# A change to a kernel

A Trainium2 kernel in Tile. Each change is traced through the code before it is run; then its result is given, and at the end why.

## The inputs

From the reference program:

~~~python
D_MODEL = 2048
BATCH = 1
SEQ = 256
DEPTH = 1
A_HEADS = 8
A_HEAD_DIM = 128
A_WIDTH = A_HEADS * A_HEAD_DIM
MOBA_BLOCK = 256
MOBA_TOPK = 3
MOBA_Q_CHUNK = 16
ROPE_THETA = 500000.0
ROPE_DIM = A_HEAD_DIM // 4
R_HEADS = 8
R_KEY_DIM = 128
R_VAL_DIM = 128
R_KWIDTH = R_HEADS * R_KEY_DIM
R_VWIDTH = R_HEADS * R_VAL_DIM
R_CHUNK = 64
N_BRANCH = 2
D_FF = 4 * D_MODEL
D_IN = 3 * A_WIDTH + 2 * R_KWIDTH + 2 * R_VWIDTH + N_BRANCH * D_MODEL
EPS = 1e-6
kernel_name = "hybrid_moba_hgrn2_gated_merge_block"
_drawn_inputs = setup_inputs
def setup_inputs(seed: int = 0) -> dict:
    key = jax.random.key(seed)
    ks = jax.random.split(key, 16)
    f32 = jnp.float32
    def nrm(k, shape, fan_in):
        return jax.random.normal(k, shape, f32) * (fan_in ** -0.5)
    def gain(k, shape):
        return 1.0 + 0.02 * jax.random.normal(k, shape, f32)
    return {
        "x": jax.random.normal(ks[0], (BATCH, SEQ, D_MODEL), f32),
        "w_in": nrm(ks[1], (DEPTH, D_MODEL, D_IN), D_MODEL),
        "b_gate": 0.02 * jax.random.normal(ks[2], (DEPTH, N_BRANCH, D_MODEL), f32),
        "attn_norm_g": gain(ks[3], (DEPTH, D_MODEL)),
        "q_norm_g": gain(ks[4], (DEPTH, A_HEAD_DIM)),
        "k_norm_g": gain(ks[5], (DEPTH, A_HEAD_DIM)),
        "hgrn_lb_logits": 0.5 * jax.random.normal(ks[6], (DEPTH + 1, R_KWIDTH), f32),
        "hgrn_out_norm_g": gain(ks[7], (DEPTH, R_VAL_DIM)),
        "w_up_a": nrm(ks[8], (DEPTH, A_WIDTH, D_MODEL), A_WIDTH),
        "w_up_r": nrm(ks[9], (DEPTH, R_VWIDTH, D_MODEL), R_VWIDTH),
        "w_out": nrm(ks[10], (DEPTH, D_MODEL, D_MODEL), D_MODEL),
        "mlp_norm_g": gain(ks[11], (DEPTH, D_MODEL)),
        "w_mlp1": nrm(ks[12], (DEPTH, D_MODEL, D_FF), D_MODEL),
        "w_mlp2": nrm(ks[13], (DEPTH, D_FF, D_MODEL), D_FF),
    }
def setup_inputs(seed=0):
    import zlib
    import numpy as np
    out = dict(_drawn_inputs(seed))
    spreads = {}
    factors = {'b_gate': 8.0,
     'attn_norm_g': 7.369,
     'q_norm_g': 8.0,
     'k_norm_g': 8.0,
     'hgrn_lb_logits': 2.976,
     'hgrn_out_norm_g': 31.956,
     'mlp_norm_g': 9.127}
    for name, (base, spread) in spreads.items():
        noise = np.random.default_rng([zlib.crc32(name.encode()), seed]).standard_normal(out[name].shape)
        drawn = base * np.exp(spread * noise) if base else spread * noise
        out[name] = jnp.asarray(drawn.astype(out[name].dtype))
    for name, factor in factors.items():
        out[name] = (out[name] * factor).astype(out[name].dtype)
    return out
~~~

## The kernel

This version passes the check below.

~~~python
from contextlib import ExitStack
import numpy as np
import concourse.bass as bass
import concourse.tile as tile
from concourse import mybir
from concourse._compat import with_exitstack
F32 = mybir.dt.float32
F32R = mybir.dt.float32r
I32 = mybir.dt.int32
AF = mybir.ActivationFunctionType
OP = mybir.AluOpType
AX = mybir.AxisListType
P = 128
T = 256
D = 2048
KD = D // P
NH = 8
FF = 8192
EPS = 1e-6
NEG = -1e30
UW = 2048
LEVELS = 8
WARM = 8
@with_exitstack
def layer_kernel(ctx: ExitStack, tc: tile.TileContext, xT, vecs, wv, wm, wg, wu, wo, w1, w2, cf, cm, out):
    nc = tc.nc
    cp = ctx.enter_context(tc.tile_pool(name="const", bufs=1))
    wp = ctx.enter_context(tc.tile_pool(name="weights", bufs=3))
    catp = ctx.enter_context(tc.tile_pool(name="cat", bufs=1))
    gp = ctx.enter_context(tc.tile_pool(name="gen", bufs=20))
    sp = ctx.enter_context(tc.tile_pool(name="small", bufs=3))
    pm = ctx.enter_context(tc.tile_pool(name="pmain", bufs=4, space=bass.MemoryType.PSUM))
    pp = ctx.enter_context(tc.tile_pool(name="pside", bufs=4, space=bass.MemoryType.PSUM))
    cnt = [0]
    def uid(s):
        cnt[0] += 1
        return f"{s}_{cnt[0]}"
    def g4(s, shape=(P, 1024), dt=F32):
        return gp.tile(list(shape), dt, tag="g", name=uid(s))
    def s1(s, dt=F32, n=256):
        return sp.tile([P, n], dt, tag=f"s{n}", name=uid(s), bufs=6 if n == 256 else 3)
    def bank(s, pool=pp):
        return pool.tile([P, 512], F32, tag="b", name=uid(s))
    units = []
    for u in range(16):
        units.append(wv[u])
    for u in range(40):
        units.append(wm[u])
    for u in range(16):
        units.append(wg[u])
    for u in range(16):
        units += [wm[40 + u], wu[u]]
    for u in range(16):
        units.append(wo[u])
    for p in range(2):
        for u in range(32):
            units.append(w1[32 * p + u])
        for u in range(32):
            units.append(w2[32 * p + u])
    split = {}
    raws = {}
    def pieces(u):
        n = 4 if u < 2 else 2 if u < 6 else 1
        w = UW // n
        return [slice(i * w, (i + 1) * w) for i in range(n)]
    def load(u):
        if u >= len(units) or u in raws:
            return
        raws[u] = wp.tile([P, UW], F32, tag="raw", name=f"raw{u}")
        for s in pieces(u):
            if u < 4:
                load_x(u, s)
            nc.sync.dma_start(raws[u][:, s], units[u][:, s])
    xr = []
    def load_x(c, s):
        if s.start == 0:
            xr.append(g4("xr", (P, 4, T)))
        if s.start % 1024 == 0:
            k = slice(s.start // 512, s.start // 512 + 2)
            nc.sync.dma_start(xr[c][:, k, :], xT[c][:, k, :])
    def cut(u):
        if u >= len(units):
            return
        hi = wp.tile([P, UW], F32R, tag="hi", name=f"hi{u}")
        lo = wp.tile([P, UW], F32R, tag="lo", name=f"lo{u}")
        raw = raws[u]
        for s in pieces(u):
            if u < 4:
                parts_of_x(range(4 * u + s.start // 512, 4 * u + s.stop // 512))
            nc.scalar.activation(hi[:, s], raw[:, s], AF.Copy)
            nc.vector.tensor_sub(lo[:, s], raw[:, s], hi[:, s].bitcast(F32))
        split[u] = (hi, lo)
    AHEAD = 2
    done = [0]
    def unit():
        u = done[0]
        done[0] += 1
        load(u + AHEAD)
        cut(u + AHEAD)
        return split.pop(u)
    side = []
    budget = [0.0]
    def step(allow=2.8):
        budget[0] = min(allow, budget[0] + allow)
        for s in list(side[:2]):
            if budget[0] <= 0:
                break
            c = next(s, None)
            if c is None:
                side.remove(s)
            else:
                budget[0] -= c
    def drain():
        while side:
            for s in list(side):
                if next(s, None) is None:
                    side.remove(s)
    NV = 16 + 16 + 32 + 3 + 16
    vt = cp.tile([P, NV], F32, name="vt")
    nc.scalar.dma_start(vt, vecs)
    warm = gp.tile([P, 512], F32R, tag="g", name="warm")
    nc.vector.memset(warm.bitcast(F32), 0.0)
    pwarm = bank("pwarm")
    for i in range(WARM):
        nc.tensor.matmul(pwarm, warm[:, :P], warm, start=True, stop=True)
    first = cp.tile([P, 1], F32, name="first")
    nc.scalar.activation(first, warm[:, :1].bitcast(F32), AF.Copy)
    for u in range(3):
        load(u)
    cft = cp.tile([P, 128 + 256], F32, name="cft")
    rope = cp.tile([32, 512], F32, name="rope")
    cmt = cp.tile([P, 128 + 5 * 64], I32, name="cmt")
    def load_consts():
        nc.sync.dma_start(cft, cf[:, :384])
        nc.sync.dma_start(rope, cf[:32, 384:896])
        nc.sync.dma_start(cmt, cm)
    ident = cft[:, :128]
    cmask = cft[:, 128:384]
    g_in = vt[:, 0:16]
    g_mlp = vt[:, 16:32]
    b_gate = vt[:, 32:64].rearrange("p (a k) -> p a k", a=2)
    g_q, g_k, g_o = (vt[:, 64 + i : 65 + i] for i in range(3))
    lbl = vt[:, 67:83].rearrange("p (a h) -> p a h", a=2)
    ones_r = cp.tile([P, P], F32R, name="ones_r")
    nc.vector.memset(ones_r.bitcast(F32), 1.0)
    ones = cp.tile([P, P], F32, name="ones")
    nc.vector.memset(ones, 1.0)
    eps_t = cp.tile([P, 1], F32, name="eps_t")
    nc.vector.memset(eps_t, EPS)
    lsc_t = cp.tile([P, 1], F32, name="lsc_t")
    nc.vector.memset(lsc_t, float(-0.5 * np.log(128.0)))
    xcat = catp.tile([P, KD, 512], F32R, tag="cat", name="xcat")
    def parts_of_x(ks):
        for k in ks:
            src = xr[k // 4][:, k % 4, :]
            nc.scalar.activation(xcat[:, k, :T], src, AF.Copy, scale=g_in[:, k : k + 1])
            nc.vector.scalar_tensor_tensor(
                xcat[:, k, T:], src, g_in[:, k : k + 1], xcat[:, k, :T].bitcast(F32), op0=OP.mult, op1=OP.subtract
            )
    for u in range(2):
        cut(u)
    def rms_rows(ps, dst, n):
        nc.scalar.activation(dst, ps, AF.Sqrt, scale=1.0 / n, bias=eps_t)
        nc.vector.reciprocal(dst, dst)
    rstd = cp.tile([P, T], F32, name="rstd")
    rcol = cp.tile([P, 2], F32, name="rcol")
    lb = cp.tile([P, 2, NH], F32, name="lb")
    def prepare():
        acc = g4("acc", (P, 4, T))
        for c in range(4):
            if c == 0:
                nc.scalar.activation(acc, xr[0], AF.Square)
            else:
                sq = g4("xsq", (P, 4, T))
                nc.scalar.activation(sq, xr[c], AF.Square)
                nc.vector.tensor_add(acc, acc, sq)
            if c % 2:
                yield 1.2 * c
        ssum = cp.tile([P, T], F32, name="ssum")
        nc.vector.tensor_reduce(ssum, acc.rearrange("p k t -> p t k"), axis=AX.X, op=OP.add)
        yield 1.2
        ps = bank("ps_ss")
        for t in range(2):
            nc.tensor.matmul(ps[:, t : t + 1], ssum[:, t * P : (t + 1) * P], ones[:, :1], start=True, stop=True)
        rms_rows(ps[:, :2], rcol, D)
        ps = bank("ps_ss")
        nc.tensor.matmul(ps[:, :T], ones, ssum, start=True, stop=True)
        rms_rows(ps[:, :T], rstd, D)
        yield 2.2
        lbm = cp.tile([P, NH], F32, name="lbm")
        lbe = cp.tile([P, 2, NH], F32, name="lbe")
        nc.vector.tensor_max(lbm, lbl[:, 0, :], lbl[:, 1, :])
        for i in range(2):
            nc.vector.tensor_sub(lbe[:, i, :], lbl[:, i, :], lbm)
        nc.scalar.activation(lbe, lbe, AF.Exp)
        nc.vector.tensor_add(lbm, lbe[:, 0, :], lbe[:, 1, :])
        nc.vector.reciprocal(lbm, lbm)
        nc.vector.tensor_mul(lb[:, 0, :], lbe[:, 0, :], lbm)
        nc.vector.tensor_scalar(lb[:, 1, :], lb[:, 0, :], -1.0, 1.0, op0=OP.mult, op1=OP.add)
        yield 1.0
    vv, ii = [[g4(n, (P, 1024)) for _ in range(2)] for n in ("v", "i")]
    def leave(c, pst):
        for t in range(2):
            dst = (vv if c < 2 else ii)[t][:, (c % 2) * 512 : (c % 2 + 1) * 512]
            nc.scalar.activation(dst, pst[t], AF.Copy, scale=rcol[:, t : t + 1])
    full = []
    for c in range(4):
        pst = [bank(f"pv{t}", pm) for t in range(2)]
        for q in range(4):
            hi, lo = unit()
            hi, lo = (x.rearrange("p (k f) -> p k f", k=4) for x in (hi, lo))
            for k in range(4):
                kk = 4 * q + k
                for t in range(2):
                    xh = xcat[:, kk, t * P : (t + 1) * P]
                    xl = xcat[:, kk, T + t * P : T + (t + 1) * P]
                    nc.tensor.matmul(pst[t], xh, hi[:, k, :], start=(kk == 0), stop=False)
                    nc.tensor.matmul(pst[t], xh, lo[:, k, :], start=False, stop=False)
                    nc.tensor.matmul(pst[t], xl, hi[:, k, :], start=False, stop=(kk == KD - 1))
            if c == 0 and q == 3:
                load_consts()
                side.append(prepare())
            step(3.6)
            if q == 3 and full:
                leave(*full.pop())
        full.append((c, pst))
    leave(*full.pop())
    def ws(parts, pst=None):
        pst = pst if pst is not None else bank("pw", pm)
        n = len(parts)
        for i, (h, l, cat) in enumerate(parts):
            if i == 0:
                nc.tensor.matmul(pst, h, cat, start=True, stop=False)
            nc.tensor.matmul(pst[:, T:], l, cat[:, :T], start=False, stop=False)
            if i > 0:
                nc.tensor.matmul(pst, h, cat, start=False, stop=(i == n - 1))
        return pst
    def unit_parts(hi, lo, cats, off=0):
        return [
            (hi[:, off + k * P : off + (k + 1) * P], lo[:, off + k * P : off + (k + 1) * P], c)
            for k, c in enumerate(cats)
        ]
    def summed(pst, dst):
        c = s1("cross")
        nc.scalar.activation(c, pst[:, T:], AF.Copy)
        nc.vector.tensor_add(dst, pst[:, :T], c)
    xcats = [xcat[:, k, :] for k in range(KD)]
    def project(dst):
        pst = ws(unit_parts(*unit(), xcats))
        s = s1("s")
        summed(pst, s)
        nc.vector.tensor_mul(dst, s, rstd)
    def to_parts(dst, src, lo_engine=None):
        nc.scalar.activation(dst[0], src, AF.Copy)
        nc.vector.tensor_sub(dst[1], src, dst[0].bitcast(F32))
    orc = [None] * NH
    oac = [None] * NH
    ro = [None] * 2
    def recur(g, q, f):
        sg = g4("rsg", (P, 4, T))
        nc.scalar.activation(sg, q, AF.Sigmoid)
        nc.scalar.activation(f, f, AF.Sigmoid)
        nc.vector.tensor_mul(q, q, sg)
        yield 1.2
        for h in range(4):
            hh = 4 * g + h
            nc.vector.tensor_scalar(
                f[:, h, :], f[:, h, :], lb[:, 1, hh : hh + 1], lb[:, 0, hh : hh + 1], op0=OP.mult, op1=OP.add
            )
        ks = g4("rks", (P, 4, T))
        nc.vector.tensor_scalar(ks, f, -1.0, 1.0, op0=OP.mult, op1=OP.add)
        sd = g4("rsd", (P, 8, P))
        nc.gpsimd.memset(sd, 0.0)
        yield 1.5
        for b in range(2):
            pd = bank("pd")
            for i in range(4):
                h, t = divmod(4 * b + i, 2)
                c = slice(t * P, (t + 1) * P)
                nc.tensor.matmul(pd[:, i * P : (i + 1) * P], ks[:, h, c], q[:, h, c], start=True, stop=True)
            nc.vector.copy_predicated(
                sd[:, 4 * b : 4 * b + 4, :],
                cmt[:, None, :128].to_broadcast([P, 4, P]),
                pd.rearrange("p (a t) -> p a t", a=4),
            )
        qp = g4("rqp", (P, 4, T))
        nc.vector.tensor_mul(qp, q, f)
        yield 2.3
        sx = g4("rsx", (P, 4, P))
        tot = f.rearrange("p h t -> p (h t)")
        for lv in range(LEVELS):
            h2 = 1 << lv
            nb = P // (2 * h2)
            pd = bank("pd")
            if lv < 7:
                for h in range(4):
                    for t in range(2):
                        i = 2 * h + t
                        if lv < 5:
                            c = slice(t * P, (t + 1) * P)
                            rhs = qp[:, h, c].rearrange("p (n a j) -> p n a j", a=2, j=h2)[:, :, 1, :]
                            nc.tensor.matmul(
                                pd[:, i * 64 : (i + 1) * 64].rearrange("p (n j) -> p n j", j=h2),
                                ks[:, h, c], rhs, start=True, stop=True,
                            )
                            continue
                        for n in range(nb):
                            at = n * 2 * h2
                            c = t * P + at
                            nc.tensor.matmul(
                                pd[at : at + h2, i * h2 : (i + 1) * h2],
                                ks[:, h, c : c + h2], qp[:, h, c + h2 : c + 2 * h2], start=True, stop=True,
                            )
                if lv < 5:
                    mk = cmt[:, 128 + 64 * lv : 192 + 64 * lv].rearrange("p (n j) -> p n j", j=h2)
                    dst = sd.rearrange("p i (n a j) -> p i n a j", a=2, j=h2)[:, :, :, 1, :]
                    nc.vector.copy_predicated(
                        dst,
                        mk[:, None, :, :].to_broadcast([P, 8, nb, h2]),
                        pd.rearrange("p (i n j) -> p i n j", i=8, j=h2),
                    )
                else:
                    for n in range(nb):
                        at = n * 2 * h2
                        nc.scalar.activation(
                            sd[at : at + h2, :, at + h2 : at + 2 * h2],
                            pd[at : at + h2, : 8 * h2].rearrange("p (i j) -> p i j", i=8), AF.Copy,
                        )
                kv = ks.rearrange("p h (n a j) -> p (h n) a j", a=2, j=h2)
                qv = qp.rearrange("p h (n a j) -> p (h n) a j", a=2, j=h2)
                tv = tot.rearrange("p (n a) -> p n a", a=2)
                n = kv.shape[1]
                nc.vector.tensor_mul(kv[:, :, 0, :], kv[:, :, 0, :], tv[:, :, 1:2].to_broadcast([P, n, h2]))
                nc.vector.tensor_mul(qv[:, :, 1, :], qv[:, :, 1, :], tv[:, :, 0:1].to_broadcast([P, n, h2]))
                nt = sp.tile([P, n], F32, tag="tot" if n > 256 else "tots", name=uid("tot"), bufs=2)
                nc.vector.tensor_mul(nt, tv[:, :, 0], tv[:, :, 1])
                tot = nt
                yield 2.2
            else:
                for h in range(4):
                    nc.tensor.matmul(
                        pd[:, h * P : (h + 1) * P], ks[:, h, :P], qp[:, h, P:], start=True, stop=True
                    )
                nc.scalar.activation(sx, pd.rearrange("p (h t) -> p h t", h=4), AF.Copy)
                yield 0.1
        o = g4("ro", (P, 4, T))
        for b in range(2):
            po = bank("po")
            for j in range(2):
                h = 2 * b + j
                hc = slice((4 * g + h) * P, (4 * g + h + 1) * P)
                nc.tensor.matmul(po[:, j * T : j * T + P], ii[0][:, hc], sd[:, 2 * h, :], start=True, stop=True)
                nc.tensor.matmul(po[:, j * T + P : (j + 1) * T], ii[0][:, hc], sx[:, h, :], start=True, stop=False)
                nc.tensor.matmul(
                    po[:, j * T + P : (j + 1) * T], ii[1][:, hc], sd[:, 2 * h + 1, :], start=False, stop=True
                )
            nc.scalar.activation(o[:, 2 * b : 2 * b + 2, :], po.rearrange("p (h t) -> p h t", h=2), AF.Copy)
        ro[g] = o
        yield 0.1
    def head_rms(x, log_scale=0.0):
        sq = g4("sq", (P, 4, T))
        nc.scalar.activation(sq, x, AF.Square)
        yield 0.1
        sh = g4("sqh", (P, 4, T), F32R)
        nc.scalar.activation(sh, sq, AF.Copy)
        sl = g4("sql", (P, 4, T), F32R)
        nc.vector.tensor_sub(sl, sq, sh.bitcast(F32))
        yield 1.2
        for b in range(2):
            pb = bank("pb")
            hs = slice(2 * b, 2 * b + 2)
            nc.tensor.matmul(pb, ones_r, sh[:, hs, :], start=True, stop=False)
            nc.tensor.matmul(pb, ones_r, sl[:, hs, :], start=False, stop=True)
            nc.scalar.activation(
                sq[:, hs, :], pb.rearrange("p (h t) -> p h t", h=2), AF.Ln, scale=1.0 / P, bias=eps_t
            )
        nc.scalar.activation(sq, sq, AF.Exp, scale=-0.5, bias=log_scale)
        yield 0.1
        return sq
    def recur_out(g, sg):
        o = ro[g]
        rs = yield from head_rms(o)
        nc.vector.scalar_tensor_tensor(o, o, g_o, rs, op0=OP.mult, op1=OP.mult)
        nc.vector.tensor_mul(o, o, sg)
        yield 2.3
        for b in range(2):
            oc = g4("orc", (P, 2, 512), F32R)
            to_parts((oc[:, :, :T], oc[:, :, T:]), o[:, 2 * b : 2 * b + 2, :])
            for j in range(2):
                orc[4 * g + 2 * b + j] = oc[:, j, :]
        yield 1.2
    shuf = [(i + 16) % 32 for i in range(32)]
    def rotate(x):
        r = gp.tile([32, 4, T], F32, tag="g", name=uid("rot"))
        nc.vector.stream_shuffle(r, x[:32], shuf)
        nc.vector.tensor_mul(x[:32], x[:32], rope[:, None, :T].to_broadcast([32, 4, T]))
        yield 2.3
        nc.vector.tensor_mul(r, r, rope[:, None, T:].to_broadcast([32, 4, T]))
        nc.vector.tensor_add(x[:32], x[:32], r)
        yield 2.3
    def attend(g, q, k):
        rq = yield from head_rms(q, lsc_t)
        nc.vector.scalar_tensor_tensor(q, q, g_q, rq, op0=OP.mult, op1=OP.mult)
        yield 1.2
        yield from rotate(q)
        rk = yield from head_rms(k)
        nc.vector.scalar_tensor_tensor(k, k, g_k, rk, op0=OP.mult, op1=OP.mult)
        yield 1.2
        yield from rotate(k)
        nmx = sp.tile([P, 8], F32, tag="c8", name=uid("nmx"), bufs=8)
        sm = sp.tile([P, 8], F32, tag="c8", name=uid("sm"), bufs=8)
        pt = []
        l0 = g4("l0", (P, 4, P))
        l1 = g4("l1", (P, 4, T))
        for t, l in ((0, l0), (1, l1)):
            w = (t + 1) * P
            mk = cmask[:, T - w :]
            per = 512 // w
            for b in range(4 // per):
                pl = bank("pl")
                for j in range(per):
                    h = b * per + j
                    nc.tensor.matmul(
                        pl[:, j * w : (j + 1) * w], q[:, h, t * P : (t + 1) * P], k[:, h, :w], start=True, stop=True
                    )
                nc.vector.tensor_add(
                    l[:, b * per : (b + 1) * per, :],
                    pl.rearrange("p (h s) -> p h s", h=per),
                    mk[:, None, :].to_broadcast([P, per, w]),
                )
            c = slice(4 * t, 4 * t + 4)
            nc.vector.tensor_reduce(nmx[:, c], l, axis=AX.X, op=OP.max, negate=True)
            for h in range(4):
                i = 4 * t + h
                nc.scalar.activation(
                    l[:, h, :], l[:, h, :], AF.Exp, bias=nmx[:, i : i + 1], accum_out=sm[:, i : i + 1]
                )
            yield 1.5 * (t + 1)
            nc.vector.reciprocal(sm[:, c], sm[:, c])
            nc.vector.tensor_mul(l, l, sm[:, c][:, :, None].to_broadcast([P, 4, w]))
            yield 0.6 * (t + 1) + 0.2
            for s in range(t + 1):
                ptr = bank("ptr")
                for h in range(4):
                    nc.tensor.transpose(ptr[:, h * P : (h + 1) * P], l[:, h, s * P : (s + 1) * P], ident)
                d = g4("pt", (P, 4, P))
                nc.scalar.activation(d, ptr.rearrange("p (h t) -> p h t", h=4), AF.Copy)
                pt.append(d)
            yield 0.1
        for b in range(2):
            po = bank("po")
            for j in range(2):
                h = 2 * b + j
                hc = slice((4 * g + h) * P, (4 * g + h + 1) * P)
                nc.tensor.matmul(po[:, j * T : j * T + P], vv[0][:, hc], pt[0][:, h, :], start=True, stop=True)
                nc.tensor.matmul(po[:, j * T + P : (j + 1) * T], vv[0][:, hc], pt[1][:, h, :], start=True, stop=False)
                nc.tensor.matmul(po[:, j * T + P : (j + 1) * T], vv[1][:, hc], pt[2][:, h, :], start=False, stop=True)
            oc = g4("oac", (P, 2, 512), F32R)
            to_parts((oc[:, :, :T], oc[:, :, T:]), po.rearrange("p (h t) -> p h t", h=2))
            for j in range(2):
                oac[4 * g + 2 * b + j] = oc[:, j, :]
        yield 1.2
    for g in range(2):
        q = g4("rq", (P, 4, T))
        f = g4("rf", (P, 4, T))
        for d in (q, f):
            for h in range(4):
                project(d[:, h, :])
                step()
        side.append(recur(g, q, f))
    for g in range(2):
        sg = g4("sgr", (P, 4, T))
        for h in range(4):
            project(sg[:, h, :])
            step()
        nc.scalar.activation(sg, sg, AF.Sigmoid)
        side.append(recur_out(g, sg))
    for g in range(2):
        q = g4("aq", (P, 4, T))
        k = g4("ak", (P, 4, T))
        for d in (q, k):
            for h in range(4):
                project(d[:, h, :])
                step()
        side.append(attend(g, q, k))
    ga = []
    for j in range(KD):
        if j % 4 == 0:
            gt = g4("ga", (P, 4, T))
        project(gt[:, j % 4, :])
        ga.append(gt[:, j % 4, :])
        step()
    drain()
    mcat = []
    for j in range(KD):
        gr = s1("gr")
        project(gr)
        sig = nc.scalar.activation(gr, gr, AF.Sigmoid, bias=b_gate[:, 1, j : j + 1])
        with tc.issue_after(sig.ins):
            nc.scalar.activation(ga[j], ga[j], AF.Sigmoid, bias=b_gate[:, 0, j : j + 1])
        hi, lo = unit()
        pr = ws(unit_parts(hi, lo, orc, 1024))
        pa = ws(unit_parts(hi, lo, oac, 0))
        r = s1("r")
        summed(pr, r)
        nc.vector.tensor_mul(r, r, gr)
        a = s1("a")
        summed(pa, a)
        nc.vector.tensor_mul(a, a, ga[j])
        nc.vector.tensor_add(a, a, r)
        if j % 2 == 0:
            mt = g4("mcat", (P, 2, 512), F32R)
        to_parts((mt[:, j % 2, :T], mt[:, j % 2, T:]), a)
        mcat.append(mt[:, j % 2, :])
    x2 = []
    for c in range(4):
        t = g4("x2", (P, 4, T))
        nc.gpsimd.dma_start(t, xT[c])
        x2.append(t)
    x2cat = catp.tile([P, KD, 512], F32R, tag="cat", name="x2cat")
    acc2 = s1("acc2")
    for j in range(KD):
        pst = ws(unit_parts(*unit(), mcat))
        d = x2[j // 4][:, j % 4, :]
        nc.vector.tensor_add(d, pst[:, :T], d)
        nc.vector.tensor_add(d, pst[:, T:], d)
        nc.scalar.activation(x2cat[:, j, :T], d, AF.Copy, scale=g_mlp[:, j : j + 1])
        nc.vector.scalar_tensor_tensor(
            x2cat[:, j, T:], d, g_mlp[:, j : j + 1], x2cat[:, j, :T].bitcast(F32), op0=OP.mult, op1=OP.subtract
        )
        if j == 0:
            nc.scalar.activation(acc2, d, AF.Square)
        else:
            sq = s1("sq2")
            nc.scalar.activation(sq, d, AF.Square)
            nc.vector.tensor_add(acc2, acc2, sq)
    rstd2 = cp.tile([P, T], F32, name="rstd2")
    x2cats = [x2cat[:, k, :] for k in range(KD)]
    acc = [[g4("acc", (P, 1024)) for _ in range(2)] for _ in range(2)]
    def turn(c):
        for t in range(2):
            ptr = bank("px")
            for j in range(4):
                nc.tensor.transpose(ptr[:, j * P : (j + 1) * P], x2[c][:, j, t * P : (t + 1) * P], ident)
            nc.scalar.activation(acc[t][c // 2][:, (c % 2) * 512 : (c % 2 + 1) * 512], ptr, AF.Copy)
    for half in range(2):
        ucat = []
        for j in range(32):
            pst = ws(unit_parts(*unit(), x2cats))
            if half == 0 and j == 0:
                ps2 = bank("ps_ss2")
                nc.tensor.matmul(ps2[:, :T], ones, acc2, start=True, stop=True)
                rms_rows(ps2[:, :T], rstd2, D)
            if half == 0 and 1 <= j <= 4:
                turn(j - 1)
            t = s1("t")
            summed(pst, t)
            nc.vector.scalar_tensor_tensor(t, t, 0.0, rstd2, op0=OP.max, op1=OP.mult)
            u2 = s1("u2")
            nc.scalar.activation(u2, t, AF.Square)
            if j % 2 == 0:
                ut = g4("ucat", (P, 2, 512), F32R)
            to_parts((ut[:, j % 2, :T], ut[:, j % 2, T:]), u2)
            ucat.append(ut[:, j % 2, :])
        for b in range(4):
            pst = [bank(f"py{t}", pm) for t in range(2)]
            for q in range(8):
                hi, lo = (w.rearrange("p (k f) -> p k f", k=4) for w in unit())
                for k in range(4):
                    kk = 4 * q + k
                    for t in range(2):
                        uh = ucat[kk][:, t * P : (t + 1) * P]
                        ul = ucat[kk][:, T + t * P : T + (t + 1) * P]
                        nc.tensor.matmul(pst[t], uh, hi[:, k, :], start=(kk == 0), stop=False)
                        nc.tensor.matmul(pst[t], uh, lo[:, k, :], start=False, stop=False)
                        nc.tensor.matmul(pst[t], ul, hi[:, k, :], start=False, stop=(kk == 31))
            for t in range(2):
                d = acc[t][b // 2][:, (b % 2) * 512 : (b % 2 + 1) * 512]
                nc.vector.tensor_add(d, pst[t], d)
                if half == 1:
                    (nc.scalar if t else nc.sync).dma_start(out[t, :, b * 512 : (b + 1) * 512], d)
def _consts():
    pos = np.arange(T, dtype=np.float32)
    inv = np.float32(500000.0) ** (-np.arange(0, 32, 2, dtype=np.float32) / np.float32(32))
    ang = (pos[:, None] * inv[None, :].astype(np.float32)).astype(np.float32)
    cos, sin = np.cos(ang).astype(np.float32).T, np.sin(ang).astype(np.float32).T
    cf = np.zeros((P, 896), np.float32)
    cf[:, :128] = np.eye(P, dtype=np.float32)
    i = np.arange(P)
    cf[:, 256:384] = np.where(i[None, :] <= i[:, None], 0.0, NEG)
    cf[:32, 384:640] = np.concatenate([cos, cos])
    cf[:32, 640:896] = np.concatenate([-sin, sin])
    cm = np.zeros((P, 128 + 5 * 64), np.int32)
    cm[:, :128] = np.eye(P)
    for lv in range(5):
        h = 1 << lv
        for c in range(64):
            b = (c // h) * 2 * h
            cm[b : b + h, 128 + 64 * lv + c] = 1
    return cf, cm
def _ws(w):
    k, f = w.shape
    return np.ascontiguousarray(w.reshape(k // P, P, f // P, P).transpose(2, 1, 0, 3))
def kernel(**inputs):
    import concourse.bacc as bacc
    from concourse.bass_utils import run_bass_kernel_spmd
    a = {n: np.asarray(v) for n, v in inputs.items()}
    w_in = a["w_in"][0]
    cols = {}
    at = 0
    for n, w in zip(("qa", "ka", "va", "qr", "fr", "ir", "gr", "ga", "gb"), [1024] * 7 + [2048] * 2):
        cols[n] = w_in[:, at : at + w]
        at += w
    wv = np.concatenate([cols["va"], cols["ir"]], axis=1)
    wv = wv.reshape(4, 4, P, 4, 512).transpose(3, 0, 2, 1, 4).reshape(16, P, UW)
    tiles = {n: _ws(cols[n]).reshape(-1, P, UW) for n in ("qa", "ka", "qr", "fr", "gr", "ga", "gb")}
    wm = np.concatenate(
        [tiles[n][4 * g : 4 * g + 4] for g in range(2) for n in ("qr", "fr")]
        + [tiles["gr"]]
        + [tiles[n][4 * g : 4 * g + 4] for g in range(2) for n in ("qa", "ka")]
        + [tiles["gb"]]
    )
    wu = np.stack([_ws(a["w_up_a"][0]), _ws(a["w_up_r"][0])], axis=2).reshape(16, P, UW)
    wo = _ws(a["w_out"][0]).reshape(16, P, UW)
    w1 = _ws(a["w_mlp1"][0]).reshape(64, P, UW)
    w2 = a["w_mlp2"][0].reshape(2, 8, 4, P, 4, 512).transpose(0, 4, 1, 3, 2, 5).reshape(64, P, UW)
    vecs = np.concatenate(
        [
            a["attn_norm_g"].reshape(16, P).T,
            a["mlp_norm_g"].reshape(16, P).T,
            a["b_gate"].reshape(32, P).T,
            a["q_norm_g"].reshape(P, 1),
            a["k_norm_g"].reshape(P, 1),
            a["hgrn_out_norm_g"].reshape(P, 1),
            a["hgrn_lb_logits"].reshape(16, P).T,
        ],
        axis=1,
    )
    xT = a["x"][0].T.reshape(4, 4, P, T).transpose(0, 2, 1, 3)
    cf, cm = _consts()
    arrays = {
        "xT": xT, "vecs": vecs, "wv": wv, "wm": wm, "wg": tiles["ga"], "wu": wu, "wo": wo,
        "w1": w1, "w2": w2, "cf": cf, "cm": cm,
    }
    arrays = {n: np.ascontiguousarray(v) for n, v in arrays.items()}
    nc = bacc.Bacc("TRN2", target_bir_lowering=False, num_devices=1)
    args = [
        nc.dram_tensor(n, v.shape, mybir.dt.from_np(v.dtype), kind="ExternalInput").ap() for n, v in arrays.items()
    ]
    out = nc.dram_tensor("out", (2, P, D), F32, kind="ExternalOutput").ap()
    with tile.TileContext(nc) as tc:
        layer_kernel(tc, *args, out)
    r = run_bass_kernel_spmd(nc, [arrays], core_ids=[0])
    got = np.asarray(r.results[0]["out"])
    return got.reshape(1, T, D)
~~~

## The check

Each version is built for the chip and then run in the instruction-level simulator with its race detector on. The run must end, and the outputs must be finite and agree with the reference within bounds. A version can fail by a data race, a semaphore race, a deadlock, NaN or inf, wrong values, a read of memory that it has not written, or a refusal by the build. The simulator fills memory that was never written with NaN and refuses most reads of bytes that still belong to an earlier tile. Tile gives a tile its slot at its first write; tiles of one tag take their slots in the order in which the code first writes them, while other ready work may be reordered; a deadlock over slots is found when the kernel is built.

## Change 1, to the kernel above

~~~diff
--- before.py
+++ after.py
@@ -55,8 +55,10 @@
     for p in range(2):
         for u in range(32):
             units.append(w1[32 * p + u])
-        for u in range(32):
-            units.append(w2[32 * p + u])
+        for b in range(4):
+            for q in range(8):
+                w = w2[32 * p + 8 * b : 32 * p + 8 * b + 8].rearrange("(u s) p f -> s p u f", s=2)
+                units.append(w[q // 4][:, :, (q % 4) * 512 : (q % 4 + 1) * 512])
     split = {}
     raws = {}
     def pieces(u):
@@ -70,7 +72,10 @@
         for s in pieces(u):
             if u < 4:
                 load_x(u, s)
-            nc.sync.dma_start(raws[u][:, s], units[u][:, s])
+            if len(units[u].shape) == 2:
+                nc.sync.dma_start(raws[u][:, s], units[u][:, s])
+            else:
+                nc.sync.dma_start(raws[u].rearrange("p (u f) -> p u f", u=4), units[u])
     xr = []
     def load_x(c, s):
         if s.start == 0:
@@ -537,12 +542,15 @@
     rstd2 = cp.tile([P, T], F32, name="rstd2")
     x2cats = [x2cat[:, k, :] for k in range(KD)]
     acc = [[g4("acc", (P, 1024)) for _ in range(2)] for _ in range(2)]
-    def turn(c):
-        for t in range(2):
-            ptr = bank("px")
-            for j in range(4):
-                nc.tensor.transpose(ptr[:, j * P : (j + 1) * P], x2[c][:, j, t * P : (t + 1) * P], ident)
-            nc.scalar.activation(acc[t][c // 2][:, (c % 2) * 512 : (c % 2 + 1) * 512], ptr, AF.Copy)
+    def turn(b):
+        for j in range(4):
+            ptr = bank("pt")
+            for t in range(2):
+                a = acc[t][b // 2][:, (b % 2) * 512 + j * P : (b % 2) * 512 + (j + 1) * P]
+                nc.tensor.transpose(ptr[:, t * P : (t + 1) * P], a, ident)
+            d = x2[b][:, j, :]
+            nc.vector.tensor_add(d, ptr[:, :T], d)
+            (nc.scalar if j % 2 else nc.sync).dma_start(out[4 * b + j], d)
     for half in range(2):
         ucat = []
         for j in range(32):
@@ -551,8 +559,6 @@
                 ps2 = bank("ps_ss2")
                 nc.tensor.matmul(ps2[:, :T], ones, acc2, start=True, stop=True)
                 rms_rows(ps2[:, :T], rstd2, D)
-            if half == 0 and 1 <= j <= 4:
-                turn(j - 1)
             t = s1("t")
             summed(pst, t)
             nc.vector.scalar_tensor_tensor(t, t, 0.0, rstd2, op0=OP.max, op1=OP.mult)
@@ -565,20 +571,24 @@
         for b in range(4):
             pst = [bank(f"py{t}", pm) for t in range(2)]
             for q in range(8):
-                hi, lo = (w.rearrange("p (k f) -> p k f", k=4) for w in unit())
+                hi, lo = (w.rearrange("p (u k f) -> p k u f", u=4, k=4) for w in unit())
                 for k in range(4):
                     kk = 4 * q + k
                     for t in range(2):
                         uh = ucat[kk][:, t * P : (t + 1) * P]
                         ul = ucat[kk][:, T + t * P : T + (t + 1) * P]
-                        nc.tensor.matmul(pst[t], uh, hi[:, k, :], start=(kk == 0), stop=False)
-                        nc.tensor.matmul(pst[t], uh, lo[:, k, :], start=False, stop=False)
-                        nc.tensor.matmul(pst[t], ul, hi[:, k, :], start=False, stop=(kk == 31))
+                        nc.tensor.matmul(pst[t], uh, hi[:, k], start=(kk == 0), stop=False)
+                        nc.tensor.matmul(pst[t], uh, lo[:, k], start=False, stop=False)
+                        nc.tensor.matmul(pst[t], ul, hi[:, k], start=False, stop=(kk == 31))
+                if half == 1 and q == 0 and b > 0:
+                    turn(b - 1)
             for t in range(2):
                 d = acc[t][b // 2][:, (b % 2) * 512 : (b % 2 + 1) * 512]
-                nc.vector.tensor_add(d, pst[t], d)
-                if half == 1:
-                    (nc.scalar if t else nc.sync).dma_start(out[t, :, b * 512 : (b + 1) * 512], d)
+                if half == 0:
+                    nc.scalar.activation(d, pst[t], AF.Copy)
+                else:
+                    nc.vector.tensor_add(d, pst[t], d)
+    turn(3)
 def _consts():
     pos = np.arange(T, dtype=np.float32)
     inv = np.float32(500000.0) ** (-np.arange(0, 32, 2, dtype=np.float32) / np.float32(32))
@@ -623,7 +633,8 @@
     wu = np.stack([_ws(a["w_up_a"][0]), _ws(a["w_up_r"][0])], axis=2).reshape(16, P, UW)
     wo = _ws(a["w_out"][0]).reshape(16, P, UW)
     w1 = _ws(a["w_mlp1"][0]).reshape(64, P, UW)
-    w2 = a["w_mlp2"][0].reshape(2, 8, 4, P, 4, 512).transpose(0, 4, 1, 3, 2, 5).reshape(64, P, UW)
+    w2 = _ws(a["w_mlp2"][0]).reshape(16, P, 4, UW)
+    w2 = np.ascontiguousarray(w2.reshape(16, P, 2, 2, UW).transpose(2, 0, 3, 1, 4)).reshape(64, P, UW)
     vecs = np.concatenate(
         [
             a["attn_norm_g"].reshape(16, P).T,
@@ -647,9 +658,9 @@
     args = [
         nc.dram_tensor(n, v.shape, mybir.dt.from_np(v.dtype), kind="ExternalInput").ap() for n, v in arrays.items()
     ]
-    out = nc.dram_tensor("out", (2, P, D), F32, kind="ExternalOutput").ap()
+    out = nc.dram_tensor("out", (16, P, T), F32, kind="ExternalOutput").ap()
     with tile.TileContext(nc) as tc:
         layer_kernel(tc, *args, out)
     r = run_bass_kernel_spmd(nc, [arrays], core_ids=[0])
     got = np.asarray(r.results[0]["out"])
-    return got.reshape(1, T, D)
+    return np.ascontiguousarray(got.reshape(D, T).T)[None]
~~~

### Trace

1. Hunks in order.
 - `units`: the w2 entries become 3-D views `[P, 4, 512]` cut from eight w2 slabs.
 - `load`: a 3-D unit is loaded by one DMA through `raws[u].rearrange("p (u f) -> p u f", u=4)`.
 - `turn`: now transposes `acc` into a pside bank, adds it into `x2`, and DMAs `x2` rows to `out[4 * b + j]`.
 - First MLP loop: the `turn(j - 1)` call for 1 <= j <= 4 goes away.
 - Second MLP loop: `hi`/`lo` are viewed as `p k u f`, `hi[:, k]` is the moving operand, and `turn(b - 1)` runs in half 1.
 - Loop end: half 0 copies PSUM to `acc`, half 1 adds. `turn(3)` follows the loops.
 - Host: w2 layout, `out` shape (16, P, T), final transpose.
 - Pool declarations, including `gp` with `bufs=20`, are untouched.

2. Do the host layout and the unit views name the same weights? `_ws(w_mlp2)` gives (16 column blocks, P, 64 k-tiles, 128). `reshape(16, P, 2, 2, UW)` splits the 64 k-tiles into p, s and 16 tiles. After `transpose(2, 0, 3, 1, 4)` the slab index is 32p + 2u + s. For b = 0, q = 0 the view takes s = 0, u = 0..3, columns 0:512, which is k-tiles 0..3. For b = 1, q = 5: slabs 40 - 32 = 8..15 of the half, s = 1, columns 512:1024, k-tiles 16 + 4 + k = 20 + k = 4q + k. For q = 7: s = 1, columns 1536:2048, k-tiles 28..31. This matches `kk = 4 * q + k`, and column block 4b + u lands in bank columns u*128. The weights agree.

3. Load and cut. `pieces(u)` has n = 1 for every u >= 6, so the 3-D branch issues one DMA covering 4 * 512 = 2048 floats per partition, all of `raws[u]`. `cut` then reads `raw[:, 0:2048]`, all of it written. Other units stay 2-D, because `wv[u]` and its kin are `[P, UW]`. No unwritten byte is read here.

4. Matmul operands. `hi.rearrange("p (u k f) -> p k u f", u=4, k=4)` has f = 128, and `hi[:, k]` is `[P, 4, 128]` with step 512, 512 columns in all. The output `pst[t]` is one 2 KiB bank of 512 fp32, which meets the one-bank limit that the Trainium skill's PSUM page states. A moving operand with more free dimensions than its output already occurs in `nc.tensor.matmul(pb, ones_r, sh[:, hs, :], ...)`. The start and stop flags are kept: kk = 0 starts, kk = 31 stops.

5. Values of `turn`. `a` is 128 tokens by 128 features; its transpose is features by tokens, with t = 0 in bank columns 0:128 and t = 1 in 128:256. `nc.vector.tensor_add(d, ptr[:, :T], d)` has one PSUM input and one SBUF input, which VectorE may take. `d = x2[b][:, j, :]` holds feature block 4b + j, the residual sum, and goes to `out[4 * b + j]`. The host's `got.reshape(D, T).T` restores (T, D). In half 1, `turn(b - 1)` follows the additions of b - 1 in the code, and `turn(3)` follows the last. Values would be right if the schedule exists.

6. Lifetimes. Question: the removed early `turn` was the last reader of `x2`; what does its removal do to tag "g"? `g4` allocates every such tile from `gp` with `tag="g"`, 20 slots. Before the change, `turn(0..3)` at j = 1..4 of half 0 read all of `x2` and first wrote the four `acc` tiles. After that, `x2`'s four slots came free, leaving 4 `acc` + 16 `ucat` = 20, an exact fit.

7. The same count after the change. `x2` is four tiles, `t = g4("x2", (P, 4, T))`. Their last accesses are now in `turn`, called only under `half == 1` or after the loops. So all four are held throughout half 0. `ucat` adds a tile at each even j: `if j % 2 == 0: ut = g4("ucat", ...)`, 32 / 2 = 16 tiles. By j = 30 of half 0 the live tiles are 4 + 16 = 20. The eight `mcat` tiles are gone by then, having their last readers in the wo loop; `orc`, `oac` and `ga` ended one loop earlier. The first half's up-projection therefore fits with no slot to spare.

8. Next first write on tag "g": `nc.scalar.activation(d, pst[t], AF.Copy)` at the end of b = 0, half 0, with d in `acc[0][0]`. The `acc` objects were created earlier, but a tile gets its slot only at its first write, and that write is now here. It is the 21st tile. Which of the 20 can be released to it?
 - An `x2` tile: only after `turn` in half 1, which reads `acc`.
 - A `ucat` tile: tile i holds kk = 2i and 2i + 1, and every b reads all kk. The last reader of even the first tile is at b = 3, q = 0 of half 0.

9. Could the matmuls of b = 1, 2, 3 run ahead of that copy and free `ucat`? `pst = [bank(f"py{t}", pm) for t in range(2)]` takes two banks per b from `pm`, which has `bufs=4`. b = 0 holds two and b = 1 holds two. b = 2 at its first matmul, t = 0, kk = 0, needs a bank, and the oldest candidates are b = 0's. Those are released only after the copies at b = 0, which wait for a "g" slot. b = 1's banks are likewise read only by copies into `acc[t][0]`, the same blocked tiles. So b = 3 is never reached.

10. The cycle is closed: the copy of b = 0 waits for a `ucat` slot, that slot waits for the matmuls of b = 3, those come after b = 2's, which wait for a PSUM bank, and that bank waits for the copy. Reordering of other ready work does not help, since each edge is a tile's slot or a data use. Had `x2` first writes been later, or `acc` earlier, the total of 4 + 4 + 16 = 24 would still exceed 20 when b = 3 runs.

11. Remaining places. `bank("pt")` in `turn` uses pside, four banks, idle otherwise by then. The name "pt" goes through `uid`, so no name clash. The output DMAs read `d` after a vector add on the same tile, a dependency that Tile orders. Nothing here fails earlier.

12. Weighing. Weight layout, operands and output layout hold. The one fault is the lifetime of `x2`: 24 tiles needed of 20 on tag "g", joined to four `pm` banks, a certain cycle on any schedule, reached in half 0 at b = 0. Forecast: the build is expected to find a deadlock over slots before anything runs.

Verdict before the run: it deadlocks (chance of passing: 3 in 100).

### Result

The version deadlocked.

~~~text
DeadlockException: Deadlock detected!
Tile acc_532_6150 (needed by I-7952, InstActivation from kernel.py::588) is waiting for a slot of tag 'g' of pool 'gen' (bufs=20); all of that tag's slots are held by ucat_541_6204, ucat_550_6301, ucat_559_6398, ucat_568_6495, ucat_577_6592, ucat_586_6689, ucat_595_6786, ucat_604_6883, ucat_613_6980, ucat_622_7077, ucat_631_7174, ucat_640_7271, ucat_649_7368, ucat_658_7465, ucat_667_7562, ucat_676_7659, x2_496_5405, x2_497_5407, x2_498_5409, x2_499_5411.
Tile py0_685_8198 (needed by I-8206, InstMatmult from kernel.py::580) is waiting for a slot of tag 'b' of pool 'pmain' (bufs=4); all of that tag's slots are held by py0_681_7710, py0_683_7954, py1_682_7711, py1_684_7955.
Tile hi171_8232 (needed by I-8234, InstActivation from kernel.py::95) is waiting for a slot of tag 'hi' of pool 'weights' (bufs=3); all of that tag's slots are held by hi168_8138, hi169_8168, hi170_8202.
Tile raw174_8320 (needed by I-8321, InstDMACopy from kernel.py::78) is waiting for a slot of tag 'raw' of pool 'weights' (bufs=3); all of that tag's slots are held by raw171_8230, raw172_8260, raw173_8290.
If the tiles on a line above must be live at the same time, raise bufs= for their tag or give some of them another tag.
  line 662, in kernel: with tile.TileContext(nc) as tc:
~~~

## Trying a fix

Steps 7 to 10 already found it: acc_532_6150 is the 21st tile behind sixteen ucat and four x2 tiles in gen's 20 slots, and py0_685_8198 is b = 2's bank behind pmain's four. The repair stages each block in the idle "tot" slots and folds it into x2.

~~~diff
--- before.py
+++ after.py
@@ -542,14 +542,15 @@
     rstd2 = cp.tile([P, T], F32, name="rstd2")
     x2cats = [x2cat[:, k, :] for k in range(KD)]
-    acc = [[g4("acc", (P, 1024)) for _ in range(2)] for _ in range(2)]
-    def turn(b):
+    stage = []
+    def turn(half, b):
+        parts = stage.pop()
         for j in range(4):
             ptr = bank("pt")
             for t in range(2):
-                a = acc[t][b // 2][:, (b % 2) * 512 + j * P : (b % 2) * 512 + (j + 1) * P]
-                nc.tensor.transpose(ptr[:, t * P : (t + 1) * P], a, ident)
+                nc.tensor.transpose(ptr[:, t * P : (t + 1) * P], parts[t][:, j * P : (j + 1) * P], ident)
             d = x2[b][:, j, :]
             nc.vector.tensor_add(d, ptr[:, :T], d)
-            (nc.scalar if j % 2 else nc.sync).dma_start(out[4 * b + j], d)
+            if half == 1:
+                (nc.scalar if j % 2 else nc.sync).dma_start(out[4 * b + j], d)
     for half in range(2):
         ucat = []
@@ -581,13 +582,11 @@
                         nc.tensor.matmul(pst[t], uh, lo[:, k], start=False, stop=False)
                         nc.tensor.matmul(pst[t], ul, hi[:, k], start=False, stop=(kk == 31))
-                if half == 1 and q == 0 and b > 0:
-                    turn(b - 1)
+                if q == 0 and b > 0:
+                    turn(half, b - 1)
+            parts = [sp.tile([P, 512], F32, tag="tot", name=uid("stage"), bufs=2) for _ in range(2)]
             for t in range(2):
-                d = acc[t][b // 2][:, (b % 2) * 512 : (b % 2 + 1) * 512]
-                if half == 0:
-                    nc.scalar.activation(d, pst[t], AF.Copy)
-                else:
-                    nc.vector.tensor_add(d, pst[t], d)
-    turn(3)
+                nc.scalar.activation(parts[t], pst[t], AF.Copy)
+            stage.append(parts)
+        turn(half, 3)
 def _consts():
     pos = np.arange(T, dtype=np.float32)
~~~

Tag "g" now holds four x2 and sixteen ucat tiles, exactly 20. The "tot" tag already has two [P, 512] slots, last used in recur, so no space is added. Each turn frees both before the next block's copies. x2 collects the residual and both halves' products, and leaves only in half 1. The remaining risk is an unseen fault in the strided weight operands or the new output path, which the build had not fully reached. Chance of passing: 88 in 100.

The patched version passed the check.

The run confirms that the four blocks' staging tiles fit into the two "tot" slots and that the values hold; the patched version was not run on a chip. The patch cures the slot fault. It gives up the change's plan of transposing in half 1 only: half 0 now transposes too, and a block's copies wait for the previous block's transposes. The build and the values were tested with all hunks together.

## Why change 1 failed

What decides the case is Tile's rule that a tile holds its slot from its first write to its last access, however early the `tile()` call stands. What protected these lines before was the order of two events: the early `turn` wrote the `acc` tiles, and let `x2` go, while few `ucat` tiles were live.

On a chip. The build stops while the instructions are being ordered, so no program exists and nothing reaches a chip.

The trace in hindsight. Steps 6 to 9 decided it: the removed early `turn`, the 20 held slots, the late first write of `acc`, and the four banks.

The count of 24 in steps 10 and 12 needs its place. In half 0 as the change writes it, b = 3 can run once `acc[0][0]` and `acc[1][0]` are written, while the `acc[t][1]` copies of b = 2 wait for b = 3 to free `ucat`. Half 0 alone could therefore do with 4 + 2 + 16 = 22 slots (not run), still over 20. Half 1 needs the full 24: the first `turn` waits for the whole product of b = 0, so all sixteen `ucat` tiles are live before any `x2` tile is freed, and the four `acc` tiles hold the sums of half 0.

The failing build ended before any values were computed. The patched version passed with the weight layout, operands and output layout of steps 2 to 4 unchanged, and with the addition into `x2` and the host transpose of step 5 kept. No step rested on a left-out line.

To carry over. When a change moves the last access or the first write of tiles on a shared tag, recount that tag's live tiles at each first write from there on, and check whether the tiles that could free a slot wait, through data or through another tag's slots such as PSUM banks, on that same write.
